# A change to a kernel

A Trainium2 kernel in raw Bass. Each change is traced through the code before it is run; then its result is given, and at the end why.

## The inputs

From the reference program:

~~~python
D_MODEL = 1024
BATCH = 1
SEQ = 256
DEPTH = 1
HEAD_DIM = 64
ATTN_HEADS_PER_GROUP = 8
DILATED_GROUPS = ((128, 1), (512, 4), (2048, 16))
N_GROUPS = 3
ATTN_WIDTH = ATTN_HEADS_PER_GROUP * HEAD_DIM
N_ATTN_HEADS = N_GROUPS * ATTN_HEADS_PER_GROUP
QBLOCK = 128
N_BUCKETS = 32
MAX_DISTANCE = 2048
RWKV_HEADS = 8
RWKV_HEAD_SIZE = 64
RWKV_WIDTH = RWKV_HEADS * RWKV_HEAD_SIZE
DECAY_LORA = 64
AAA_LORA = 64
GN_EPS = 64e-5
RMS_EPS = 1e-6
QKV_COLS = 3 * N_GROUPS * ATTN_WIDTH
OFF_ATTN_GATE = QKV_COLS
OFF_RWKV = OFF_ATTN_GATE + ATTN_WIDTH
RWKV_SHIFT_COLS = 3 * RWKV_WIDTH + DECAY_LORA + AAA_LORA
OFF_RWKV_GATE = OFF_RWKV + RWKV_SHIFT_COLS
OFF_MERGE = OFF_RWKV_GATE + RWKV_WIDTH
IN_COLS = OFF_MERGE + 2 * D_MODEL
MIX_WIDTH = D_MODEL
HYENA_WIDTH = MIX_WIDTH // 2
HYENA_ORDER = 2
HYENA_GROUPS = 8
SHORT_CONV_WIDTH = 3
FILTER_EMB_DIM = 33
FILTER_BANDS = (FILTER_EMB_DIM - 1) // 2
FILTER_HIDDEN = 64
DECAY_TARGET = 1e-2
FAST_DECAY_PCT = 0.3
ATTN_HEADS = 4
def setup_inputs(seed=0):
    out = dict(first_inputs(seed))
    for name, value in second_inputs(seed + 1).items():
        if name != "x":
            out[name + "_2"] = value
    return out
def setup_inputs(seed=0):
    import zlib
    import numpy as np
    out = dict(_drawn_inputs(seed))
    spreads = {}
    factors = {'rwkv_ln_b': 5.019,
     'conv_b_2': 2.732,
     'filt_b1_2': 3.309,
     'filt_b2_2': 3.254,
     'filt_freq_2': 5.897,
     'hyena_norm_g_2': 5.452,
     'lambda_q2_2': 8.0,
     'lambda_k2_2': 8.0,
     'subln_g_2': 6.777,
     'ffn_norm_g_2': 5.143,
     'final_norm_g_2': 2.839}
    for name, (base, spread) in spreads.items():
        noise = np.random.default_rng([zlib.crc32(name.encode()), seed]).standard_normal(out[name].shape)
        drawn = base * np.exp(spread * noise) if base else spread * noise
        out[name] = jnp.asarray(drawn.astype(out[name].dtype))
    for name, factor in factors.items():
        out[name] = (out[name] * factor).astype(out[name].dtype)
    return out
~~~

## The kernel

This version passes the check below. Parts that the changes do not touch are left out, as marked.

~~~python
import itertools
from contextlib import ExitStack
import concourse.bass as bass
from concourse import mybir
F32 = mybir.dt.float32
ALU = mybir.AluOpType
ACT = mybir.ActivationFunctionType
AX = mybir.AxisListType
P = 128
T = 256
TT = T // P
D = 1024
KC = D // P
HD = 64
NG, NH = 3, 8
CH = 64
# ... lines 17 to 44 left out
def spread(x, axis, n):
    dims = [list(d) for d in x.ap]
    dims.insert(axis, [0, n])
    return bass.AP(x.tensor, x.offset, dims)
# ... lines 49 to 52 left out
def constants():
# ... lines 54 to 106 left out
    first = (np.arange(128) > 0).astype(np.float32)[:, None]
    c["c_dist"] = np.concatenate([dist.reshape(2, 128, 256).transpose(1, 0, 2).reshape(128, 512), first], axis=1)
    c["c_slots"] = np.concatenate([np.tile(np.arange(1, 33)[None], (128, 1)), np.ones((128, 128)), i[None] < i[:, None]], axis=1)
    return {k: np.ascontiguousarray(v, dtype=np.float32) for k, v in c.items()}
def program(nc, A, out):
    ctx = ExitStack()
    with ctx:
# ... lines 114 to 116 left out
        arena = ctx.enter_context(nc.sbuf_tensor("arena", [P, ARENA], F32))
        psum = ctx.enter_context(nc.psum_tensor("psum", [P, 8, 512], F32))
        bias_rows = nc.dram_tensor("bias_rows", (NG * NH, 640), F32, kind="Internal").ap()
# ... lines 120 to 166 left out
        ident, anti = csq[:, 0:128], csq[:, 128:256]
# ... lines 168 to 215 left out
        UPR = region(F0 + 5882, 12, 2, P + 2)
# ... lines 217 to 223 left out
        first = region(F0 + 17194, 1)
# ... lines 225 to 242 left out
        E, CAP, FF = 16, 32, 2816
# ... lines 244 to 276 left out
        HT = region(F0 + 3834, FPP, CAP)
        HP = region(F0 + 4538, FPP, CAP)
        YS = region(F0 + 3834, 2, QUARTER)[:, :, 0:512]
        XC = region(F0 + 5242, KC, CAP)
        og4 = region(F0 + 5498, TT, 4 * CAP)
        ohot = region(F0 + 5754, TT, CAP)
        assert F0 + 5754 + TT * CAP <= F0 + 5888
# ... lines 284 to 289 left out
        picks = region(R0 + 128, CAP + T)
        slotsr, before = picks[:, 0:CAP], picks[:, CAP:CAP + T]
        rank = region(R0 + 416, TT, E)
        OC = region(R0 + 448, TT, P)
        SQJ = [region(R0 + 448, 512), region(F0 + 7936, 512)]
        beaten = region(R0 + 448, TT, T)
# ... lines 296 to 302 left out
        stat = small[:, 256:280]
        NHALF = small[:, 16:32]
        aff = small[:, 280:312].rearrange("p (a e) -> p a e", a=TT)
        S = {}
# ... lines 307 to 321 left out
        for name in ["r_in", "n3_tr", "n3_evac", "n3_evac2", "r_mm", "r_neg", "r_exp", "aff_ready", "aff_tr", "rank_ready",
# ... lines 323 to 405 left out
        def _(sp):
            for a in range(TT):
                sp.dma_start(xres[:, a, :], A["x"][a * P:a * P + P, :]).then_inc(S[f"tile{a}_moved"], 16)
            for n, (name, src) in enumerate(blocks[:-1]):
# ... lines 410 to 412 left out
                if name[0:2] == "up":
                    dst = wb_up[(n + 1) % NB]
                else:
                    dst = wb[(n + 1) % NB][:, :, 0:src.shape[2]]
                sp.dma_start(dst, src).then_inc(wload[(n + 1) % NB], 16)
# ... lines 418 to 420 left out
            def second_out(n, name, src):
                count, value = released[blocks[n - NB][0]]
                sp.wait_ge(count, value)
                sp.dma_start(wb[(n + 1) % NB], src).then_inc(wload[(n + 1) % NB], 16)
# ... lines 425 to 445 left out
        def _(pool):
# ... lines 447 to 463 left out
            for r in range(4):
                src = bass.AP(bias_rows.tensor, r, [[4, 64], [640, NH], [1, T]])
                o = 64 * (r % 2)
                pool.dma_start(bias[o:o + 64, r // 2, :, 0:T], src).then_inc(S["bias_in"], 16)
                for g in (1, 2):
                    src = bass.AP(bias_rows.tensor, g * NH * 640 + 512, [[1, 64], [640, NH], [1, 64]])
                    c0 = T + 64 * (g - 1)
                    pool.dma_start(bias[o:o + 64, r // 2, :, c0:c0 + 64], src).then_inc(S["bias_in"], 16)
# ... lines 472 to 492 left out
            def power(count, dst, src, n):
                pool.wait_ge(S["mean_in"], count)
                nc.gpsimd.tensor_tensor(dst, src, NHALF[:, 0:n], ALU.pow).then_inc(S["root_in"], 1)
# ... lines 496 to 505 left out
            for a in range(TT):
                pool.wait_ge(S["mean_in"], 11 + a)
                nc.gpsimd.tensor_tensor(stat[:, 6 + a:7 + a], stat[:, 4 + a:5 + a], NHALF[:, 0:1], ALU.pow).then_inc(S["rs_ready"], 1)
# ... lines 509 to 515 left out
        def _(act):
# ... lines 517 to 521 left out
            for a in range(TT):
                act.wait_ge(S[f"tile{a}_moved"], 16)
                act.activation(hn[:, a, :], xres[:, a, :], ACT.Square, accum_out=small[:, a:a + 1]).then_inc(S["sq_sum"], 1)
# ... lines 525 to 529 left out
            def evac(j):
                act.wait_ge(S["proj_ready"], j + 1)
                blk, c, rhs, dst, scale = tiles[j]
                src = psum[:, bank_of(j), 0:T if rhs is not None else 512]
                if j >= G_TILE:
                    act.activation(dst, src, ACT.Tanh, scale=scale).then_inc(S["proj_evac"], 1)
                elif j >= Z_TILE:
                    act.activation((ZR if blk == "rgate" else ZA)[:, c, :], src, ACT.Tanh, scale=0.5)
                    act.activation(dst, src, ACT.Copy).then_inc(S["proj_evac"], 1)
                else:
                    if blk in ("q0", "q1", "q2", "k1", "k2"):
                        src, dst = src.rearrange("p (j r) -> p r j", r=4), dst.rearrange("p (r j) -> p r j", r=4)
                    act.activation(dst, src, ACT.Copy, scale=scale).then_inc(S["proj_evac"], 1)
# ... lines 543 to 594 left out
            def exponents(n):
                i = n % 2
                act.wait_ge(S["neg_max"], n + 1)
                for e in range(2):
                    act.activation(LG[:, i, e, :], LG[:, i, e, :], ACT.Exp, bias=small[:, 232 + 2 * i + e:233 + 2 * i + e],
                                   accum_out=small[:, 236 + 2 * i + e:237 + 2 * i + e]).then_inc(S["expd"], 1)
# ... lines 601 to 611 left out
            def out1_square(i):
                act.wait_ge(S["out1_mm"], i + 1)
                act.activation(SQ[:, i // 2, 512 * (i % 2):512 * (i % 2) + 512], psum[:, i, :], ACT.Square, accum_out=small[:, 96 + i if i < 2 else 106 + i:97 + i if i < 2 else 107 + i]).then_inc(S["sq_sum"], 1)
            def x1_square(a):
                for n in range(2):
                    act.wait_ge(S["x1_ready"], 2 * a + n + 1)
                    act.activation(SQ[:, a, 512 * n:512 * n + 512], xres[:, a, 512 * n:512 * n + 512], ACT.Square,
                                   accum_out=small[:, 112 + 2 * a + n:113 + 2 * a + n]).then_inc(S["sq_sum"], 1)
            def h2_right(a, bank):
                act.wait_ge(S["n2_tr"], 2 * a + 2)
                for k in range(4, KC):
                    act.activation(h2T[:, k, a * P:a * P + P], psum[:, bank, (k - 4) * P:(k - 3) * P], ACT.Copy, scale=col("attn_g", k)).then_inc(S["n2_evac"], 1)
# ... lines 624 to 643 left out
            def evac2(j):
# ... lines 645 to 647 left out
                if name[0:2] == "hy":
                    f = 4 * int(name[2]) + c
                    src = psum[:, b, 0:T].rearrange("p (h t) -> p h t", h=2)
                    act.activation(UPR[:, f, :, 1:P + 1], src, ACT.Copy)
# ... lines 652 to 676 left out
            def exponents2(n):
                act.wait_ge(S["l2_neg"], n + 1)
                for c in range(2):
                    act.activation(LG2[:, n % 2, c, :], LG2[:, n % 2, c, :], ACT.Exp, bias=small[:, 176 + 2 * (n % 2) + c:177 + 2 * (n % 2) + c],
                                   accum_out=small[:, 180 + 2 * (n % 2) + c:181 + 2 * (n % 2) + c]).then_inc(S["l2_exp"], 1)
# ... lines 682 to 699 left out
            def square2(count, a, n):
# ... lines 701 to 703 left out
                act.activation(SQJ[n], xres[:, a, 512 * n:512 * n + 512], ACT.Square,
                               accum_out=stat[:, 2 * a + n:2 * a + n + 1]).then_inc(S["sq_sum"], 1)
            def square2_half(n):
# ... lines 707 to 709 left out
                act.activation(SQJ[1][:, n * T:n * T + T], xres[:, 1, 512 + n * T:512 + n * T + T], ACT.Square,
                               accum_out=stat[:, c:c + 1]).then_inc(S["sq_sum"], 1)
            def router_exp(a):
                act.wait_ge(S["r_neg"], a + 1)
                act.activation(aff[:, a, :], psum[:, 2 - a, 0:E], ACT.Exp, bias=stat[:, 10 + a:11 + a], scale=stat[:, 6 + a:7 + a],
                               accum_out=stat[:, 12 + a:13 + a]).then_inc(S["r_exp"], 1)
            def x_turned(count, bank, a, k0, k1):
                act.wait_ge(S["n3_tr"], count)
                act.activation(xT[:, k0:k1, a * P:a * P + P], psum[:, bank, 0:(k1 - k0) * P].rearrange("p (k t) -> p k t", t=P), ACT.Copy).then_inc(S["n3_evac"], 1)
# ... lines 719 to 728 left out
            for e in range(E):
                gate, up = banks(e)
# ... lines 731 to 741 left out
            for i, q in enumerate((0, 2, 1, 3)):
                act.wait_ge(S["sc_mm"], E + i)
                act.activation(junk[:, 512 * q:512 * q + 512], psum[:, 4 + q, :], ACT.Square, accum_out=small[:, 224 + q:225 + q]).then_inc(S["sq3_sum"], 1)
# ... lines 745 to 750 left out
        def _(pe):
# ... lines 752 to 756 left out
            for a in range(TT):
                pe.wait_ge(S["hn_ready"], a + 1)
                for k in range(KC):
                    bank = 4 if a and k >= 6 else 2 * a + k // 4
                    last = nc.tensor.transpose(psum[:, bank, (k % 4) * P:(k % 4) * P + P], hn[:, a, k * P:k * P + P], ident)
# ... lines 762 to 765 left out
            def project(j, k0=0, k1=KC):
                blk, c, rhs, dst, scale = tiles[j]
                if k0 == 0:
# ... lines 769 to 773 left out
                    if rhs is hR or rhs is None:
                        pe.wait_ge(S["ones_set"], 2)
                    before = [i for i in range(j) if bank_of(i) == bank_of(j)]
                    if before:
                        pe.wait_ge(S["proj_evac"], before[-1] + 1)
                o = psum[:, bank_of(j), 0:T]
                for k in range(k0, k1):
                    if rhs is not None:
# ... lines 782 to 788 left out
                if k1 == KC:
# ... lines 790 to 821 left out
            for w, src in enumerate((BT, KT, prT[:, 8:12, :])):
# ... lines 823 to 826 left out
                for c in range(NCH):
                    for h in range(NH):
                        r, f, o, at = 64 * (h % 2), h // 2, side(h), (2 * c + h // 4) * CH
                        last = mm(psum[o:o + 64, 2 * w + h % 2, at:at + CH], src[r:r + 64, f, c * CH:c * CH + CH], ident[r:r + 64, r:r + 64], start=True, stop=True)
# ... lines 831 to 834 left out
            for cp in range(2):
# ... lines 836 to 838 left out
                for c in (2 * cp, 2 * cp + 1):
                    for bank, src in ((0, BT), (2, KT)):
                        for h in range(NH):
                            r, f, o, q = 64 * (h % 2), h // 2, side(h), (2 * (c % 2) + h // 4) * 128
                            ar = AR[r:r + 64, f, c, :, :].rearrange("p a b -> p (a b)")
                            last = mm(psum[o:o + 64, bank + h % 2, q:q + 128], src[r:r + 64, f, c * CH:c * CH + CH], ar, start=True, stop=True)
# ... lines 845 to 955 left out
            for c in range(NCH):
                a = c // 2
                for f in range(FT):
                    o, at, q = 64 * (f % 2), a * T + f // 2 * P + c % 2 * CH, c % 2 * T + f // 2 * P
                    last = nc.tensor.transpose(psum[:, 4 + f % 2, at:at + CH], Y[o:o + 64, a, q:q + P], ident[o:o + 64, o:o + 64])
# ... lines 961 to 979 left out
            def turned(n):
# ... lines 981 to 983 left out
                for e in range(2):
                    for i in range(3):
                        last = nc.tensor.transpose(psum[:, 4 + e, i * P:i * P + P], LG[:, n % 2, e, i * P:i * P + P], ident)
# ... lines 987 to 1038 left out
            def out1(i, k0=0, k1=KC):
                name = f"out{i % 2}"
                a = i // 2
                if k0 == 0:
                    weights_in(pe, name)
                for k in range(k0, k1):
# ... lines 1045 to 1047 left out
                if k1 == KC:
# ... lines 1049 to 1056 left out
            def h2_turn(a, bank):
                pe.wait_ge(S["hn_ready"], 3 + a)
                for k in range(KC):
                    last = nc.tensor.transpose(psum[:, bank + k // 4, (k % 4) * P:(k % 4) * P + P], hn2[:, a, k * P:k * P + P], anti if a else ident)
                    if k % 4 == 3:
                        last.then_inc(S["n2_tr"], 1)
            def spectrum(i, bank, src):
                for o in range(2):
                    for a in range(1):
                        last = mm(psum[:, bank + o, :], filt[:, i, :], src[:, o, :], start=True, stop=True)
# ... lines 1067 to 1097 left out
            def project2(j, k0=0, k1=KC, t0=0, t1=T):
                name, c = tiles2[j]
                if k0 == 0:
# ... lines 1101 to 1105 left out
                for k in range(k0, k1):
# ... lines 1107 to 1110 left out
                if k1 == KC and t1 == T:
                    last.then_inc(S["p2_ready"], 1)
            def u_turn(g, count, bank):
                pe.wait_ge(S["u_conv"], count)
                for a in range(TT):
                    for f in range(4):
                        last = nc.tensor.transpose(psum[:, bank + a, f * P:f * P + P], UC[:, 4 * g + f, a * P:a * P + P], ident)
                    last.then_inc(S["u_tr"], 1)
            def forward(n, c):
# ... lines 1120 to 1124 left out
                for part in range(2):
                    for j in range(2):
                        last = mm(psum[:, (2 if c else 6) + part, j * T:j * T + T], fwd[:, part, j, :], ZZ[:, c, part, :], start=True, stop=True)
                last.then_inc(S["z_mm"], 1)
            def inverse(n, c):
                pe.wait_ge(S["spec"], 2 * n + c + 1)
                for part in range(2):
                    for j in range(2):
                        last = mm(psum[:, 4 + c, part * T:part * T + T], inv[:, part, j, :], SPY[:, c, part, j * T:j * T + T], start=(j == 0), stop=(j == 1))
# ... lines 1134 to 1181 left out
            def out2(i, k0, k1):
                name = f"out2_{i // 2}"
                a = i % 2
                if k0 == 0:
                    weights_in(pe, name)
                for k in range(k0, k1):
                    last = mm(psum[:, i, :], mixT[:, k, a * P:a * P + P], block_of(name)[:, k, :], start=(k == 0), stop=(k == KC - 1))
                if k1 == KC:
# ... lines 1190 to 1195 left out
            for f in range(4):
                for a in range(TT):
                    o = (f % 2) * T + a * P
                    last = nc.tensor.transpose(psum[:, 2 + f // 2, o:o + P], ZN[:, a, f * P:f * P + P], anti if a else ident)
# ... lines 1200 to 1204 left out
                elif n == 4:
                    pe.wait_ge(S["p2_evac"], N2)
                    out2(0, 0, 4)
                elif n == 5:
                    out2(2, 0, 4)
                    logits2(7)
                elif n == 6:
                    out2(1, 0, 3)
                else:
                    out2(1, 3, 4)
            def o_turn(a, bank):
                pe.wait_ge(S["o2_norm"], a + 1)
                for f in range(4):
                    last = nc.tensor.transpose(psum[:, bank, f * P:f * P + P], OA[:, a, f, :], anti if a else ident)
                last.then_inc(S["m2_tr"], 1)
            project2(17)
            pe.wait_ge(S["m_evac"], 4)
            for n in range(8):
                if n < 6:
                    logits2(n + 1)
                h, tile = UNITS2[n]
                pe.wait_ge(S["l2_prob"], n + 1)
                if n:
                    pe.wait_ge(S["l2_turned"], n)
                for s in range(TT):
                    last = nc.tensor.transpose(psum[:, 3, s * P:s * P + P], LG2[:, n % 2, 0, s * P:s * P + P], ident)
                last.then_inc(S["l2_tr"], 1)
                filler(n)
                pe.wait_ge(S["l2_turned"], n + 1)
                for s in range(TT):
                    last = mm(psum[:, 6 + tile, h * P:h * P + P], PT2[:, n % 2, s, :], v2[:, s, h * P:h * P + P], start=(s == 0), stop=(s == 1))
                last.then_inc(S["o2_mm"], 1)
            def out2_last(n, k0, k1):
                if n and k0 == 0:
                    pe.wait_ge(S["o2_sb"], 2)
                for k in range(k0, k1):
                    last = mm(psum[:, 7 if n else 3, 0:T], mixT[:, k, P:2 * P], block_of("out2_1")[:, k, n * T:n * T + T], start=(k == 0), stop=(k == KC - 1))
                if k1 == KC:
                    last.then_inc(S["x2_mm"], 1)
            out2_last(0, 0, 4)
            o_turn(0, 4)
            out2_last(1, 0, 4)
            pe.wait_ge(S["m_evac"], 5)
            out2(0, 4, 8)
            o_turn(1, 5)
            out2(2, 4, 8)
            pe.wait_ge(S["m2_evac"], 1)
            def x_turn(bank, a, k0, k1):
                for k in range(k0, k1):
                    last = nc.tensor.transpose(psum[:, bank, (k - k0) * P:(k - k0) * P + P], xres[:, a, k * P:k * P + P], ident)
                last.then_inc(S["n3_tr"], 1)
            def router(a, k0, k1):
                for k in range(k0, k1):
                    last = mm(psum[:, 2 - a, 0:E], xT[:, k, a * P:a * P + P], wr[:, k, :], start=(k == 0), stop=(k == KC - 1))
                if k1 == KC:
                    last.then_inc(S["r_mm"], 1)
            out2(1, 4, 8)
            pe.wait_ge(S["x2_ready"], 2)
            x_turn(4, 0, 0, 4)
            x_turn(5, 0, 4, 8)
            pe.wait_ge(S["x2_ready"], 3)
            x_turn(6, 1, 0, 4)
            out2_last(0, 4, 8)
            pe.wait_ge(S["n3_evac"], 2)
            pe.wait_ge(S["g_scaled"], 1)
            router(0, 0, 8)
            out2_last(1, 4, 8)
            pe.wait_ge(S["x2_ready"], 4)
            x_turn(4, 1, 4, 6)
            pe.wait_ge(S["n3_evac"], 3)
            router(1, 0, 2)
            pe.wait_ge(S["x2_ready"], 5)
            x_turn(0, 1, 6, 8)
            router(1, 2, 4)
            pe.wait_ge(S["n3_evac2"], 1)
            router(1, 4, 6)
            pe.wait_ge(S["n3_evac2"], 2)
            router(1, 6, 8)
            def warm(n):
                for _ in range(n):
# ... lines 1285 to 1291 stand in the diff
                pe.wait_ge(S["rank_ready"], 1)
                pe.wait_ge(S["xc_ready"], 1)
                for a in range(TT):
                    last = nc.tensor.transpose(psum[:, 6, a * E:a * E + E], work[0][0:E, a * P:a * P + P], ident[0:E, 0:E])
                last.then_inc(S["rank_tr"], 1)
            seen = [0]
            def arrive(pos):
# ... lines 1299 to 1309 stand in the diff
                arrive(pos + FF)
                k, b = i % 8, banks(e)[i // 8]
                for n in range(2):
                    for j in range(4):
                        o = spot(pos) + j * QUARTER + n * HALFQ
                        last = mm(psum[32 * j:32 * j + CAP, b + n, 0:HALFQ], XC[:, k, :], region(o, HALFQ), start=(k == 0), stop=(k == KC - 1))
                last.then_inc(S["piece_used"], 1)
            def scatter(e):
                for n in range(2):
                    for a in range(TT):
                        if e == E - 1:
                            pe.wait_ge(S["y3_sb"], E)
                            if n:
                                pe.wait_ge(S["y3b_sb"], 1)
                        last = mm(psum[:, 4 + 2 * a + n, :], OC[:, a, :], YS[:, 1 - n, :], start=(e == 0), stop=(e == E - 1))
                        if e == E - 1 or a + n == 2:
                            last.then_inc(S["sc_mm"], 1)
            def residual():
                pe.wait_ge(S["root_in"], 11)
                for q in range(4):
# ... lines 1330 to 1340 stand in the diff
                    gather(0, 5, 6, 8)
            for e in range(E):
                gate, up = banks(e)
                if e:
                    pe.wait_ge(S["xc_ready"], 4 + e)
                for i in range(0 if e else 4, 16):
                    if e == 0 and i in (4, 6):
                        pe.wait_ge(S["xc_ready"], i // 2 + 1)
                    product(e, i)
                    if e == 0 and i == 7:
                        rank_turn()
                pe.wait_ge(S["h_ready"], e + 1)
                pe.wait_ge(S["og_ready"], e + 1)
                for a in range(TT):
                    last = nc.tensor.transpose(psum[:, up + 1, a * P:a * P + P], og4[:, a, :], ident)
                last.then_inc(S["o_tr"], 1)
                if e < E - 1:
                    pe.wait_ge(S["ohot_ready"], e + 2)
                    gather(e + 1, up, 0, 8)
                for i in range(FPP):
                    g = i % 4
                    for n in range(2):
                        pos = e * 3 * MAT + 2 * MAT + i * D + n * 512
                        arrive(pos + 512)
                        last = mm(psum[32 * g:32 * g + CAP, gate + 1 - n, :], HT[:, i, :], region(spot(pos), 512), start=(i < 4), stop=(i >= FPP - 4))
                        if pos + 512 in marks:
                            last.then_inc(S["piece_used"], 1)
                pe.wait_ge(S["oc_ready"], e + 1)
                if e == 0:
                    pe.wait_ge(S["xc_ready"], 4)
                if e < E - 1:
                    pe.wait_ge(S["y3_sb"], e + 1)
                if e == E - 2:
                    residual()
                scatter(e)
        @block.vector
        def _(dve):
            V = nc.vector
            link = Line(dve, S["dve_line"])
            def evacuated(a, k0, k1):
                V.tensor_tensor(hT[:, k0:k1, a * P:a * P + P], psum[:, 2 * a + k0 // 4, 0:(k1 - k0) * P].rearrange("p (k t) -> p k t", t=P),
                                spread(col("pre_g", k0, k1 - k0), 2, P), ALU.mult).then_inc(S["h_evac"], 1)
            V.memset(blank, 0.0).then_inc(S["blank_set"], 1)
            for a in range(TT):
                dve.wait_ge(S["sq_sum"], a + 1)
                V.tensor_scalar(small[:, 2 + a:3 + a], small[:, a:a + 1], 1.0 / D, 1e-6, ALU.mult, ALU.add).then_inc(S["mean_in"], 1)
            for a in range(TT):
                dve.wait_ge(S["root_in"], a + 1)
                V.tensor_scalar(hn[:, a, :], xres[:, a, :], small[:, 4 + a:5 + a], None, ALU.mult).then_inc(S["hn_ready"], 1)
            dve.wait_ge(S["first_params"], 32)
            dve.wait_ge(S["hT_ready"], 1)
            evacuated(0, 0, 4)
            dve.wait_ge(S["hT_ready"], 3)
            evacuated(1, 0, 4)
            dve.wait_ge(S["hT_ready"], 4)
            evacuated(1, 4, 6)
            V.tensor_scalar(small[:, 16:24], cols[:, COLS["w0"][0]:COLS["a0"][1]], 0.5, None, ALU.mult)
            dve.wait_ge(S["bias_mm"], 1)
            V.tensor_tensor(brow[0:24, 0:512], psum[0:24, 6, :], maskT[0:24, 0:512], ALU.add).then_inc(S["bias_row"], 1)
            V.tensor_tensor(brow[0:24, 512:640], psum[0:24, 7, 0:128], maskT[0:24, 512:640], ALU.add).then_inc(S["bias_row"], 1)
            def token_shift(i):
                n, t0 = (4, (5, 1, 9)[i]) if i < 3 else (1, 0)
                dve.wait_ge(S["proj_evac"], t0 + n)
                src = prT[:, 4 * i:4 * i + n, :]
                V.tensor_scalar(SHIFT[:, 0:n, 0:1], src[:, :, 0:1], -1.0, None, ALU.mult)
                link(V.tensor_tensor(SHIFT[:, 0:n, 1:T], src[:, :, 0:T - 1], src[:, :, 1:T], ALU.subtract))
                for f in range(n):
                    last = V.scalar_tensor_tensor(src[:, f, :], SHIFT[:, f, :], col("mix", 4 * i + f), src[:, f, :], ALU.mult, ALU.add)
                return last
            token_shift(3).then_inc(S["low_in"], 1)
            dve.wait_ge(S["more_params"], 32)
            r4, k4 = prT[:, 0:4, :], prT[:, 4:8, :]
            dve.wait_ge(S["lowexp"], 1)
            link(V.tensor_scalar(LD, LD, -0.5 * E_HALF, -0.5 * E_HALF, ALU.mult, ALU.add))
            link(V.tensor_scalar(AA, AA, 0.5, 0.5, ALU.mult, ALU.add))
            for f in range(FT):
                last = V.tensor_tensor_scan(CS[:, f, :], CSTART, LD[:, f, :], 0.0, ALU.mult, ALU.add)
            link(last)
            V.tensor_tensor(LD, CS, LD, ALU.subtract).then_inc(S["cs_ready"], 1)
# ... lines 1420 to 1451 left out
            def masked(dst, cp, bank, off, step, mask):
                src = psum[:, bank:bank + 2, :].rearrange("p b (q w) -> p b q w", w=step)[:, :, 0:4, off:off + CH]
                return V.tensor_tensor(dst[:, :, 4 * cp:4 * cp + 4, :], src, spread(spread(mask, 1, 4), 1, 2), ALU.mult)
            for cp in range(2):
# ... lines 1456 to 1462 left out
                V.tensor_tensor(mMTfar[:, 4 * cp:4 * cp + 4, :], far_side, spread(US2, 1, 4), ALU.mult)
# ... lines 1464 to 1467 left out
            def over(mask):
                return spread(mask, 1, 16)
# ... lines 1470 to 1475 left out
            link(V.tensor_tensor(mMTfar, mMTfar, spread(I64, 1, NH), ALU.add))
# ... lines 1477 to 1490 left out
            for c in range(NCH):
# ... lines 1492 to 1503 left out
                V.tensor_tensor(ST, ST, spread(PC[:, :, c], 2, CH), ALU.mult).then_inc(S["s_done"], 1)
# ... lines 1505 to 1516 left out
            link(V.tensor_tensor(Y3, Y3, spread(mu, 2, HD), ALU.subtract))
# ... lines 1518 to 1522 left out
            link(V.tensor_tensor(Y3, Y3, spread(rs, 2, HD), ALU.mult))
            dve.wait_ge(S["rows_in"], 32)
            Y4 = Y.rearrange("p a (c w) -> p (a c) w", c=2)
            link(V.tensor_tensor(Y4, Y4, spread(rows[:, 0:AW // 2], 1, NCH), ALU.mult))
            link(V.tensor_tensor(Y4, Y4, spread(rows[:, AW // 2:AW], 1, NCH), ALU.add))
            link(V.tensor_tensor(T3, TV.rearrange("p a (h v) -> p (a h) v", h=NH), spread(small[:, 48:64], 2, HD), ALU.mult))
# ... lines 1529 to 1600 left out
            def filter_taps(i):
# ... lines 1602 to 1605 left out
                if a == 0:
                    link(V.scalar_tensor_tensor(fB, psum[:, b + 1, :], first, decay[:, a, :], ALU.mult, ALU.mult))
# ... lines 1608 to 1638 left out
            def h2_left(a, bank):
                dve.wait_ge(S["n2_tr"], 2 * a + 1)
                V.tensor_tensor(h2T[:, 0:4, a * P:a * P + P], psum[:, bank, :].rearrange("p (k t) -> p k t", k=4),
                                spread(col("attn_g", 0, 4), 2, P), ALU.mult).then_inc(S["n2_evac2"], 1)
# ... lines 1643 to 1666 left out
            def convolved(j0):
                f0 = 4 * int(tiles2[j0][0][2]) + tiles2[j0][1]
                dve.wait_ge(S["p2_evac"], j0 + 2)
                up = UPR[:, f0:f0 + 2, :, :]
                V.tensor_copy(up[:, :, 0, P + 1:P + 2], up[:, :, 1, P:P + 1])
                link(V.tensor_copy(up[:, :, 1, P + 1:P + 2], up[:, :, 0, P:P + 1]))
# ... lines 1673 to 1686 left out
            def scaled(n, c):
                link(V.tensor_tensor(ZU[:, c, :, :], ZZ[:, c, :, :], spread(skip[:, n, c * T:c * T + T], 1, 2), ALU.mult))
# ... lines 1689 to 1733 left out
            scaled(0, 0)
            scaled(0, 1)
            convolved(4)
            scales(1)
            multiplied(0, 0)
            multiplied(0, 1)
            convolved(6)
            gates(0)
            conv_end(0, 0)
            convolved(8)
            conv_end(0, 1)
            dve.wait_ge(S["zz_ready"], 3)
            scaled(1, 0)
            scaled(1, 1)
            multiplied(1, 0)
            convolved(10)
            multiplied(1, 1)
            gates(1)
            conv_end(1, 0)
            conv_end(1, 1)
            g3 = lambda x: x.rearrange("p a (h v) -> p a h v", v=64)
            sums = small[:, 144:160].rearrange("p (a h) -> p a h", a=TT)
            for c in range(2):
                dve.wait_ge(S["z_sq"], c + 1)
                last = V.tensor_reduce(sums[:, :, 4 * c:4 * c + 4], g3(half(ZQ, c)), AX.X, ALU.add)
            link(last)
            V.tensor_scalar(small[:, 144:160], small[:, 144:160], 1.0 / 64, 1e-6, ALU.mult, ALU.add).then_inc(S["mean_in"], 1)
            dve.wait_ge(S["root_in"], 8)
            roots = small[:, 160:176].rearrange("p (a h) -> p a h", a=TT)
            V.tensor_tensor(g3(ZN), g3(ZF), spread(roots, 3, 64), ALU.mult).then_inc(S["hy_norm"], 1)
            dve.wait_ge(S["lam_exp"], 1)
            link(V.tensor_tensor(small[:, 142:143], small[:, 140:141], small[:, 141:142], ALU.subtract))
            link(V.tensor_scalar(small[:, 142:143], small[:, 142:143], 0.2, None, ALU.add))
            link(V.tensor_scalar(small[:, 143:144], col("subln"), 0.8, None, ALU.mult))
            def biased2(n):
                (h, tile), i = UNITS2[n], n % 2
                dve.wait_ge(S["l2_mm"], n + 1)
                if n >= 2:
                    dve.wait_ge(S["l2_tr"], n - 1)
                L = LG2[:, i, :, :]
                link(V.scalar_tensor_tensor(L, spread(dist[:, tile * T:tile * T + T], 1, 2), -(2.0 ** (-2.0 * (h + 1))),
                                            psum[:, 4:6, 0:T], ALU.mult, ALU.add))
                V.tensor_reduce(small[:, 176 + 2 * i:178 + 2 * i], L, AX.X, ALU.max, negate=True).then_inc(S["l2_neg"], 1)
            def o_mean(a):
                dve.wait_ge(S["o2_sq"], a + 1)
                s = small[:, 192 + 4 * a:196 + 4 * a]
                link(V.tensor_reduce(s, OSQ[:, a], AX.X, ALU.add))
                V.tensor_scalar(s, s, 1.0 / P, 1e-6, ALU.mult, ALU.add).then_inc(S["mean_in"], 1)
            def o_scaled(a):
                dve.wait_ge(S["root_in"], 9 + a)
                V.tensor_tensor(OA[:, a], OA[:, a], spread(small[:, 208 + 4 * a:212 + 4 * a], 2, P), ALU.mult).then_inc(S["o2_norm"], 1)
            biased2(0)
            for n in range(8):
                i = n % 2
                L = LG2[:, i, :, :]
                dve.wait_ge(S["l2_exp"], 2 * n + 2)
                link(V.reciprocal(small[:, 184:186], small[:, 180 + 2 * i:182 + 2 * i]))
                link(V.tensor_tensor(small[:, 185:186], small[:, 185:186], small[:, 142:143], ALU.mult))
                link(V.tensor_scalar(L[:, 1, :], L[:, 1, :], small[:, 185:186], None, ALU.mult))
                V.scalar_tensor_tensor(L[:, 0, :], L[:, 0, :], small[:, 184:185], L[:, 1, :], ALU.mult, ALU.subtract).then_inc(S["l2_prob"], 1)
                if n < 7:
                    biased2(n + 1)
                dve.wait_ge(S["l2_tr"], n + 1)
                V.tensor_copy(PT2[:, i, :, :], psum[:, 3, 0:T].rearrange("p (s t) -> p s t", s=TT)).then_inc(S["l2_turned"], 1)
                if n == 6:
                    o_mean(0)
            o_scaled(0)
            o_mean(1)
            o_scaled(1)
            dve.wait_ge(S["m2_tr"], 2)
            V.tensor_scalar(mixT[:, 4:KC, P:2 * P], psum[:, 5, :].rearrange("p (f t) -> p f t", f=4), small[:, 143:144], None, ALU.mult).then_inc(S["m2_evac"], 1)
            dve.wait_ge(S["r_in"], 32)
            V.tensor_tensor(wr, wr, spread(col("ffn_g", 0, 8), 2, E), ALU.mult).then_inc(S["g_scaled"], 1)
            def residual(count, i):
                dve.wait_ge(S["x2_mm"], count)
                x = xres[:, i % 2, 512 * (i // 2):512 * (i // 2) + 512]
                V.tensor_tensor(x, psum[:, i, :], x, ALU.add).then_inc(S["x2_ready"], 1)
            def inverse_rms(a):
                dve.wait_ge(S["sq_sum"], 15 if a else 12)
# ... lines 1813 to 1822 stand in the diff
                link(V.tensor_reduce(stat[:, 8 + a:9 + a], psum[:, 2 - a, 0:E], AX.X, ALU.max, negate=True))
                V.tensor_tensor(stat[:, 10 + a:11 + a], stat[:, 8 + a:9 + a], stat[:, 6 + a:7 + a], ALU.mult).then_inc(S["r_neg"], 1)
            def shares(a):
                dve.wait_ge(S["r_exp"], a + 1)
                link(V.reciprocal(stat[:, 14 + a:15 + a], stat[:, 12 + a:13 + a]))
                V.tensor_scalar(aff[:, a, :], aff[:, a, :], stat[:, 14 + a:15 + a], None, ALU.mult).then_inc(S["aff_ready"], 1)
            residual(1, 0)
            residual(2, 2)
            residual(3, 1)
            inverse_rms(0)
            def last_residual(n):
                dve.wait_ge(S["x2_mm"], 4 + n)
                x = xres[:, 1, 512 + n * T:512 + n * T + T]
                V.tensor_tensor(x, psum[:, 7 if n else 3, 0:T], x, ALU.add).then_inc(S["x2_ready"], 1)
            def last_turned(n):
                dve.wait_ge(S["n3_tr"], 4 + n)
                V.tensor_copy(xT[:, 4 + 2 * n:6 + 2 * n, P:2 * P], psum[:, 0 if n else 4, 0:2 * P].rearrange("p (k t) -> p k t", t=P)).then_inc(S["n3_evac2"], 1)
            last_residual(0)
            top_logit(0)
            dve.wait_ge(S["sq_sum"], 14)
            link(V.tensor_tensor(stat[:, 21:22], stat[:, 2:3], stat[:, 3:4], ALU.add))
            last_residual(1)
            last_turned(0)
            last_turned(1)
            inverse_rms(1)
# ... lines 1848 to 1863 stand in the diff
                    link(V.max(top8[0:E, :], src))
                    dst = work[i % 2][0:E, :]
                    link(V.match_replace(dst, top8[0:E, :], src, -1.0))
                    src = dst
                sel, run = work[0][0:E, :], affT[0:E, :]
                link(V.tensor_scalar(sel, src, 0.0, None, ALU.is_lt))
                link(V.tensor_tensor_scan(run, spread(before[0:E, 0], 1, T), sel, 0.0, ALU.mult, ALU.add))
                V.tensor_tensor(sel, sel, run, ALU.mult).then_inc(S["rank_ready"], 1)
            def chosen(e):
                for a in range(TT):
# ... lines 1874 to 1881 stand in the diff
            def gathered(count, bank, k0, k1):
                dve.wait_ge(S["x_gather"], count)
                V.tensor_tensor(XC[:, k0:k1, :], psum[:, bank, 0:(k1 - k0) * CAP].rearrange("p (k c) -> p k c", c=CAP),
                                spread(col("ffn_g", k0, k1 - k0), 2, CAP), ALU.mult).then_inc(S["xc_ready"], 1)
            def weighed(e):
                for a in range(TT):
                    last = V.tensor_scalar(og4[:, a, :].rearrange("p (r c) -> p r c", r=4), spread(slotsr, 1, 4), rank[:, a, e:e + 1], aff[:, a, e:e + 1],
# ... lines 1889 to 1898 stand in the diff
            chosen(1)
            for e in range(E):
                gate, up = banks(e)
                dve.wait_ge(S["g_expd"], e + 1)
                link(V.tensor_scalar(GE, GE, 1.0, None, ALU.add))
                link(V.reciprocal(GE, GE))
                ge = GE.rearrange("p (n x) -> p n x", n=2)
                link(V.tensor_tensor(ge, psum[:, gate:gate + 2, 0:HALFQ], ge, ALU.mult))
                dve.wait_ge(S["piece_used"], used_at(e * 3 * MAT + 2 * MAT))
                hp = HP.rearrange("p i (n q) -> p n q i", n=2)
                split = lambda x: x.rearrange("p n (q i) -> p n q i", i=FPP)
                link(V.tensor_tensor(hp, split(psum[:, up:up + 2, 0:HALFQ]), split(ge), ALU.mult))
                V.transpose(HT.rearrange("p i c -> p (i c)"), HP.rearrange("p i c -> p (i c)")).then_inc(S["h_ready"], 1)
# ... lines 1912 to 1918 stand in the diff
            dve.wait_ge(S["piece_used"], used_at(E * 3 * MAT))
            V.tensor_copy(YS[:, 0, :], psum[:, banks(E - 1)[0], :]).then_inc(S["y3b_sb"], 1)
            def last_mean(a):
                dve.wait_ge(S["sq3_sum"], 3 + a)
                s = small[:, 228 + a:229 + a]
                link(V.tensor_tensor(s, small[:, 224 + 2 * a:225 + 2 * a], small[:, 225 + 2 * a:226 + 2 * a], ALU.add))
                V.tensor_scalar(s, s, 1.0 / D, 1e-6, ALU.mult, ALU.add).then_inc(S["mean_in"], 1)
            def gained(i, q):
                a, n = q // 2, q % 2
                dve.wait_ge(S["sq3_sum"], i + 1)
                V.tensor_tensor(XG[:, a, 512 * n:512 * n + 512], psum[:, 4 + q, :], finalg[:, 512 * n:512 * n + 512], ALU.mult).then_inc(S["gain_done"], 1)
            dve.wait_ge(S["r_in"], 48)
            gained(0, 0)
            gained(1, 2)
            last_mean(0)
            gained(2, 1)
            last_mean(1)
            gained(3, 3)
            dve.wait_ge(S["root_in"], 13)
            dve.wait_ge(S["gain_done"], 4)
            for n in range(2):
                x = XG[:, 1, 512 * n:512 * n + 512]
                V.tensor_scalar(x, x, small[:, 231:232], None, ALU.mult).then_inc(S["out_ready"], 1)
def kernel(**inputs):
    import numpy as _np
    import concourse.bacc as _bacc
    from concourse import mybir as _mybir
    from concourse.bass_utils import run_bass_kernel_spmd as _run
    i = {k: _np.asarray(v) for k, v in inputs.items()}
    pc = lambda a: a.reshape(-1, 128).T
    by_eight = lambda a: a.reshape(128, 8)
    dealt = lambda a: a.reshape(-1, 128, 8).transpose(0, 2, 1).reshape(-1, 1024)
    half = lambda a: _np.concatenate([a.reshape(-1, 1), a.reshape(-1, 1)])
    cols = _np.concatenate([by_eight(i["pre_norm_gain"]), pc(i["rwkv_shift_mix"]), pc(i["rwkv_w0"]), pc(i["rwkv_a0"]), pc(i["rwkv_k_k"]),
                            pc(i["rwkv_k_a"]), pc(i["rwkv_r_k"]), by_eight(i["attn_norm_g_2"]), pc(i["conv_w_2"]), pc(i["conv_b_2"]),
                            pc(i["subln_g_2"]), by_eight(i["ffn_norm_g_2"]), pc(i["hyena_norm_g_2"]), half(i["filt_b1_2"]),
                            half(i["filt_b2_2"]), half(i["filt_freq_2"])], axis=1)
    by_side = _np.stack([i[n].reshape(2, 2, 128).transpose(1, 0, 2) for n in ("rwkv_ln_w", "rwkv_ln_b")], axis=1)
    rows = _np.concatenate([dealt(i["post_norm_gain"]).reshape(-1), by_side.reshape(-1)] + [i[n].reshape(-1) for n in ("hyena_skip_2", "final_norm_g_2",
                                                       "lambda_q1_2", "lambda_k1_2", "lambda_q2_2", "lambda_k2_2")])
    arrays = {"x": dealt(i["x"][0]), "cols": cols, "rows": rows, "low_up": _np.concatenate([i["rwkv_w_up"][0], i["rwkv_a_up"][0]]),
              "rel_bias": i["rel_bias"], "w_in": i["w_in"][0], "w_up_attn": i["w_up_attn"][0], "w_up_rwkv": i["w_up_rwkv"][0],
              "w_out": dealt(i["w_out"][0]), "w_in_2": i["w_in_2"][0], "w_out_2": dealt(i["w_out_2"][0]), "filt_w1": i["filt_w1_2"][0],
              "filt_w2": i["filt_w2_2"][0], "filt_w3": i["filt_w3_2"][0], "w_router": i["w_router_2"][0],
              "w_gate": i["w_gate_2"][0], "w_up": i["w_up_2"][0], "w_down": i["w_down_2"][0]}
    arrays.update(constants())
    nc = _bacc.Bacc("TRN2", target_bir_lowering=False, num_devices=1, dynamic_dma_scratch_size=2048)
    A, feed = {}, {}
    for name, a in arrays.items():
        a = _np.ascontiguousarray(a)
        feed["in_" + name] = a
        A[name] = nc.dram_tensor("in_" + name, a.shape, _mybir.dt.from_np(a.dtype), kind="ExternalInput").ap()
    out = nc.dram_tensor("out_0", (T, D), F32, kind="ExternalOutput").ap()
    program(nc, A, out)
    r = _run(nc, [feed], core_ids=[0])
    return r.results[0]["out_0"].reshape(1, T, D)
~~~

## The check

Each version is built for the chip and then run in the instruction-level simulator with its race detector on. The run must end, and the outputs must be finite and agree with the reference within bounds. A version can fail by a data race, a semaphore race, a deadlock, NaN or inf, wrong values, a read of memory that it has not written, or a refusal by the build. The simulator fills memory that was never written with NaN and refuses most reads of bytes that still belong to an earlier tile.

## Change 1, to the kernel above

~~~diff
--- before.py
+++ after.py
@@ -1285,7 +1285,7 @@
                     mm(psum[:, 3, 0:P], ident, ident, start=True, stop=True)
             for a in range(TT):
                 pe.wait_ge(S["aff_ready"], a + 1)
-                nc.tensor.transpose(psum[:, 5, a * P:a * P + P], spread(aff[:, a, 0], 1, P), ident).then_inc(S["aff_tr"], 1)
+                nc.tensor.transpose(psum[:, 0 if a else 5, 0:P], spread(aff[:, a, 0], 1, P), ident).then_inc(S["aff_tr"], 1)
                 nc.tensor.transpose(psum[0:E, 4, a * P:a * P + P], aff[:, a, :], ident).then_inc(S["aff_tr"], 1)
                 warm(7 if a else 4)
             def rank_turn():
@@ -1299,11 +1299,12 @@
                 while starts[seen[0]] < pos:
                     pe.wait_ge(arrived[seen[0] % NA], 16 * (seen[0] // NA + 1))
                     seen[0] += 1
-            def gather(e, bank, k0, k1):
+            def gather(e, bank, k0, k1, first=None):
                 for k in range(k0, k1):
                     for a in range(TT):
                         x = xres[:, a, k * P:k * P + P]
-                        last = mm(psum[:, bank, (k - k0) * CAP:(k - k0) * CAP + CAP], x, ohot[:, a, :], start=(a == 0), stop=(a == 1))
+                        o = (k - (k0 if first is None else first)) * CAP
+                        last = mm(psum[:, bank, o:o + CAP], x, ohot[:, a, :], start=(a == 0), stop=(a == 1))
                 last.then_inc(S["x_gather"], 1)
             def product(e, i):
                 pos = e * 3 * MAT + i * FF
@@ -1330,11 +1331,13 @@
                     mm(psum[:, 4 + q, :], ident, XN[:, q // 2, q % 2 * 512:q % 2 * 512 + 512], start=False, stop=False)
             pe.wait_ge(S["ohot_ready"], 1)
             gather(0, 6, 0, 2)
-            gather(0, 7, 2, 4)
+            gather(0, 7, 2, 3)
             for i in range(4):
                 if i % 2 == 0:
                     pe.wait_ge(S["xc_ready"], i // 2 + 1)
                 product(0, i)
+                if i == 0:
+                    gather(0, 7, 3, 4, first=2)
                 if i == 1:
                     gather(0, 4, 4, 6)
                 if i == 3:
@@ -1813,10 +1816,10 @@
                 one, other = (20, 21) if a else (0, 1)
                 link(V.tensor_tensor(stat[:, 4 + a:5 + a], stat[:, one:one + 1], stat[:, other:other + 1], ALU.add))
                 V.tensor_scalar(stat[:, 4 + a:5 + a], stat[:, 4 + a:5 + a], 1.0 / D, 1e-6, ALU.mult, ALU.add).then_inc(S["mean_in"], 1)
-            def ties(a):
-                n = (a + 1) * P
-                link(V.scalar_tensor_tensor(beaten[:, 1, 0:n], psum[:, 5, 0:n], aff[:, a, 0:1], before[:, T - n:T], ALU.is_equal, ALU.mult,
-                                            accum_out=stat[:, 17 + 2 * a:18 + 2 * a]))
+            def counted(a, tile, op, column, part):
+                src = psum[:, 0 if tile else 5, 0:P]
+                weight = before[:, P:T] if op == ALU.is_equal else spread(before[:, 0], 1, P)
+                return V.scalar_tensor_tensor(beaten[:, part // 2, part % 2 * P:part % 2 * P + P], src, aff[:, a, 0:1], weight, op, ALU.mult, accum_out=stat[:, column:column + 1])
             def top_logit(a):
                 dve.wait_ge(S["r_mm"], a + 1)
                 dve.wait_ge(S["rs_ready"], a + 1)
@@ -1848,16 +1851,12 @@
             shares(0)
             top_logit(1)
             dve.wait_ge(S["aff_tr"], 1)
-            ties(0)
+            counted(0, 0, ALU.is_equal, 16, 0)
+            link(counted(0, 0, ALU.is_gt, 17, 1))
             shares(1)
-            def first_rank(a):
-                mine, ahead = aff[:, a, 0:1], stat[:, 16 + 2 * a:18 + 2 * a]
-                last = V.scalar_tensor_tensor(beaten[:, 0], psum[:, 5, 0:T], mine, spread(before[:, 0], 1, T), ALU.is_gt, ALU.mult, accum_out=ahead[:, 0:1])
-                if a:
-                    ties(a)
-                else:
-                    link(last)
-                link(V.scalar_tensor_tensor(rank[:, a, 0:1], ahead[:, 0:1], 1.0, ahead[:, 1:2], ALU.add, ALU.add))
+            link(V.scalar_tensor_tensor(rank[:, 0, 0:1], stat[:, 16:17], 1.0, stat[:, 17:18], ALU.add, ALU.add))
+            dve.wait_ge(S["aff_ready"], 2)
+            counted(1, 0, ALU.is_ge, 18, 2)
             def other_ranks():
                 src = affT[0:E, :]
                 for i in range(CAP // 8):
@@ -1874,8 +1873,12 @@
                     last = V.tensor_scalar(ohot[:, a, :], slotsr, rank[:, a, e:e + 1], stat[:, 6 + a:7 + a], ALU.is_equal, ALU.mult)
                 last.then_inc(S["ohot_ready"], 1)
             dve.wait_ge(S["aff_tr"], 3)
-            first_rank(0)
-            first_rank(1)
+            counted(0, 1, ALU.is_gt, 19, 0)
+            counted(1, 1, ALU.is_gt, 22, 1)
+            link(counted(1, 1, ALU.is_equal, 23, 3))
+            V.tensor_tensor(rank[:, 0, 0:1], rank[:, 0, 0:1], stat[:, 19:20], ALU.add)
+            link(V.tensor_tensor(stat[:, 22:23], stat[:, 22:23], stat[:, 18:19], ALU.add))
+            link(V.scalar_tensor_tensor(rank[:, 1, 0:1], stat[:, 22:23], 1.0, stat[:, 23:24], ALU.add, ALU.add))
             chosen(0)
             dve.wait_ge(S["aff_tr"], 4)
             link(V.tensor_copy(affT[0:E, :], psum[0:E, 4, 0:T]))
@@ -1889,10 +1892,10 @@
                                            ALU.is_equal, ALU.mult)
                 last.then_inc(S["og_ready"], 1)
             gathered(1, 6, 0, 2)
-            gathered(2, 7, 2, 4)
+            gathered(3, 7, 2, 4)
             weighed(0)
-            gathered(3, 4, 4, 6)
-            gathered(4, 5, 6, 8)
+            gathered(4, 4, 4, 6)
+            gathered(5, 5, 6, 8)
             other_ranks()
             dve.wait_ge(S["rank_tr"], 1)
             link(V.tensor_copy(rank[:, :, 1:E], psum[:, 6, 0:TT * E].rearrange("p (a e) -> p a e", a=TT)[:, :, 1:E]))
@@ -1912,7 +1915,7 @@
                 dve.wait_ge(S["o_tr"], e + 1)
                 V.tensor_copy(OC.rearrange("p a t -> p (a t)"), psum[:, up + 1, 0:T]).then_inc(S["oc_ready"], 1)
                 if e < E - 1:
-                    gathered(5 + e, up, 0, 8)
+                    gathered(6 + e, up, 0, 8)
                     weighed(e + 1)
                 if e < E - 2:
                     chosen(e + 2)
~~~

### Trace

**Step 1. Hunks in order.**
- PE transposes: tile 1's row of expert-0 affinities moves from bank 5 columns 128:256 to bank 0 columns 0:128. Tile 0 stays in bank 5 columns 0:128. `aff_tr` increments keep their count.
- `gather` gains `first`, an origin for the column offset in the bank.
- The start of expert 0: `gather(0, 7, 2, 4)` splits into `gather(0, 7, 2, 3)` and, after `product(0, 0)`, `gather(0, 7, 3, 4, first=2)`. `x_gather` gains one increment.
- `ties` becomes `counted`: 128-wide comparisons writing quarters of `beaten` and a chosen `stat` column.
- The DVE code around `shares(1)`: `first_rank` goes; tile-0 comparisons come earlier, and a wait on `aff_ready` 2 appears.
- After `aff_tr` 3: three comparisons and three sums, using `stat` columns 19, 22, 23.
- `gathered` counts become 1, 3, 4, 5 and `6 + e`.

**Step 2. Is bank 0 free when the transpose of tile 1 writes it?** Its last use is `x_turn(0, 1, 6, 8)`, read by `last_turned(1)` on DVE, which increments `n3_evac2` to 2. PE runs `pe.wait_ge(S["n3_evac2"], 2)` before `router(1, 6, 8)`, which precedes the transposes. The older content, out2 tile 0, was read by `residual(1, 0)`, before the `x2_ready` count of 5 that PE awaits. `router` uses banks 2 and 1, and `warm` bank 3. Bank 0 is free.

**Step 3. Can PE write a bank that DVE reads at that time?** The Trainium skill says that two engines on one PSUM bank and quadrant collide even at different columns. `aff_tr` reaches 1 at bank 5, 2 at bank 4, 3 at bank 0, 4 at bank 4.
- From `aff_tr` 1 DVE reads bank 5 in `counted(0, 0, ...)` twice; PE then writes bank 4 and bank 3.
- `shares(1)` releases PE through `aff_ready` 2. PE then writes bank 0 while `counted(1, 0, ALU.is_ge, 18, 2)` reads bank 5. These are different banks, which is what the move provides.
- From `aff_tr` 3 DVE reads bank 0 while PE writes bank 4, then bank 3.
- ACT's `router_exp(1)` reads bank 1 only.

No pairing shares a bank.

**Step 4. Does a later PE write reach bank 0 or 5 too soon?** Expert products use `banks(e)`, whose definition is left out, and bank 0 may be among them. PE first passes `pe.wait_ge(S["ohot_ready"], 1)`. That increment comes from `chosen(0)`, behind the linked rank sums and all reads of banks 0 and 5 on the in-order DVE. `gather(0, 5, 6, 8)` is later still. The order holds.

**Step 5. Rank arithmetic.** `before` is ones in columns 0:128 and `j < p` in 128:256. Rank should be 1 plus the greater ones plus the equal ones earlier.
- Tile 0: column 16 has equals within the tile under the triangle `before[:, P:T]`; 17 has greater within the tile; 19 has greater in tile 1. The sum is 16 + 1 + 17 + 19. Tile 1 has no earlier tokens, so no equals belong there.
- Tile 1: column 18 has `is_ge` against tile 0, whose tokens are all earlier, so greater plus equal; 22 greater within; 23 equal under the triangle. The sum is 22 + 18 + 1 + 23.

Operand order is `src op mine`, as in the removed `is_gt` line. The sums equal the old ones exactly, as counts are small integers.

**Step 6. Which source does each call use?** `counted(a, tile, ...)` has `src = psum[:, 0 if tile else 5, 0:P]`, so `counted(1, 0, ...)` reads tile 0 and `counted(0, 1, ...)` reads tile 1, matching the transposes. `mine` is `aff[:, a, 0:1]`. Source, weight and destination are each 128 by 128; only one tensor input lies in PSUM, which VectorE allows.

**Step 7. Same-engine reads after writes.** The skill warns that VectorE's drain does not protect a following read.
- Columns 16 and 17: the second `counted` is linked, and the first precedes it in a strict FIFO.
- `aff[:, 1, 0:1]`: `shares(1)` increments `aff_ready` unlinked, and `dve.wait_ge(S["aff_ready"], 2)` stands before `counted(1, 0, ...)`.
- `rank[:, 0, 0:1]` is linked, then updated after the link on column 23's `counted`, which also covers 18, 19 and 22.
- The update of rank 0 is unlinked, but two linked instructions follow it before `chosen(0)`. The sum in column 22 is linked before rank 1 uses it.

Link's class body is left out; its use throughout is a wait on the instruction given.

**Step 8. `beaten` and `stat` extents.** Parts 0 to 3 fall at [0, 0:128], [0, 128:256], [1, 0:128], [1, 128:256] of a 2 by 256 region, inside it. Parts 0 and 1 are rewritten later, after links. `SQJ[0]` shares these 512 columns; `inverse_rms(1)` awaited `sq_sum` 15, so ACT's squares are over. `OC` is written much later on DVE itself. `stat` is 24 columns, so 22 and 23 are the last two and `aff` starts at column 280. Printed users take 0 to 15, 20 and 21. The column `c` in `square2_half` is left out, but those writes are over by `sq_sum` 15.

**Step 9. Could the `aff` or `before` reads be of unwritten bytes?** `before` comes with `picks`, already read at this place by the removed `ties(0)`; the load itself is left out. Column 0 lies in the same constant `c_slots`. `aff[:, 0, 0]` was written before `aff_ready` 1, which the transpose awaited.

**Step 10. `x_gather` counts.** PE issues: bank 6 gives 1; bank 7 k=2 gives 2; after `product(0, 0)` bank 7 k=3 gives 3; bank 4 gives 4; bank 5 gives 5; `gather(1, ...)` gives 6. `gathered(1)`, `gathered(3, 7, 2, 4)`, `(4, 4, ..)`, `(5, 5, ..)`, and `6 + e`: 6 at e=0, 13 at e=7, 20 at e=14, while `gather(15)` is the 20th increment. They agree. Nobody now waits for 2, which is harmless.

**Step 11. Deadlock across the split?** `product(0, 0)` needs `xc_ready` 1, from `gathered(1)`, which needs only `x_gather` 1. Then k=3 is gathered, `product(0, 1)` uses k=1 only, and `product(0, 2)` awaits `xc_ready` 2 from `gathered(3)`. `gathered` still increments `xc_ready` four times before expert 1, so `4 + e` stands. The chain has no cycle in the printed lines.

**Step 12. Bank 7 contents.** With `first=2`, k=3 gives o = 32, so columns 32:64, as `gathered(3, 7, 2, 4)` reads 0:64. The k=3 start clears written bits of the bank, not data, and the k=2 pair is complete, so its values survive. With `first=None` the offsets are the old ones. DVE does not touch bank 7 before count 3.

**Step 13. Is `ohot` still expert 0's at the delayed gather?** `chosen(1)` overwrites it only after `gathered(5, 5, 6, 8)`, hence after all five gathers. In the loop `chosen(e + 2)` follows `gathered(6 + e)`, after `gather(e + 1)`. The buffer is safe.

**Step 14. Weighing.** No fault was found. The riskiest new access is DVE's read of bank 5 in `counted(1, 0, ...)` while PE writes tile 1's row, and `psum[:, 0 if a else 5, 0:P]` closes it. The remaining doubt lies in left-out lines, such as an unseen waiter on `x_gather`. The forecast is a pass.

Verdict before the run: it passes the check (chance of passing: 90 in 100).

### Result

The version passed the check. It also gave the right result on a Trainium2 chip.

## Why change 1 passed

A near version failed with a data race:

~~~text
RaceCondition: Single-core race (core 0)
WRITE(arena) without proper synchronization with prior op WRITE(arena) which is DVE instruction #463, but this WRITE is only synchronized with DVE instructions through #461.
[cut]
~~~

From that version to this one:

~~~diff
--- before.py
+++ after.py
@@ -1817,8 +1817,8 @@
                 link(V.tensor_tensor(stat[:, 4 + a:5 + a], stat[:, one:one + 1], stat[:, other:other + 1], ALU.add))
                 V.tensor_scalar(stat[:, 4 + a:5 + a], stat[:, 4 + a:5 + a], 1.0 / D, 1e-6, ALU.mult, ALU.add).then_inc(S["mean_in"], 1)
-            def counted(a, tile, op, column):
+            def counted(a, tile, op, column, part):
                 src = psum[:, 0 if tile else 5, 0:P]
                 weight = before[:, P:T] if op == ALU.is_equal else spread(before[:, 0], 1, P)
-                return V.scalar_tensor_tensor(beaten[:, tile, 0:P], src, aff[:, a, 0:1], weight, op, ALU.mult, accum_out=stat[:, column:column + 1])
+                return V.scalar_tensor_tensor(beaten[:, part // 2, part % 2 * P:part % 2 * P + P], src, aff[:, a, 0:1], weight, op, ALU.mult, accum_out=stat[:, column:column + 1])
             def top_logit(a):
                 dve.wait_ge(S["r_mm"], a + 1)
@@ -1852,10 +1852,10 @@
             top_logit(1)
             dve.wait_ge(S["aff_tr"], 1)
-            counted(0, 0, ALU.is_equal, 16)
-            link(counted(0, 0, ALU.is_gt, 17))
+            counted(0, 0, ALU.is_equal, 16, 0)
+            link(counted(0, 0, ALU.is_gt, 17, 1))
             shares(1)
             link(V.scalar_tensor_tensor(rank[:, 0, 0:1], stat[:, 16:17], 1.0, stat[:, 17:18], ALU.add, ALU.add))
             dve.wait_ge(S["aff_ready"], 2)
-            counted(1, 0, ALU.is_ge, 18)
+            counted(1, 0, ALU.is_ge, 18, 2)
             def other_ranks():
                 src = affT[0:E, :]
@@ -1874,7 +1874,7 @@
                 last.then_inc(S["ohot_ready"], 1)
             dve.wait_ge(S["aff_tr"], 3)
-            counted(0, 1, ALU.is_gt, 19)
-            counted(1, 1, ALU.is_gt, 22)
-            link(counted(1, 1, ALU.is_equal, 23))
+            counted(0, 1, ALU.is_gt, 19, 0)
+            counted(1, 1, ALU.is_gt, 22, 1)
+            link(counted(1, 1, ALU.is_equal, 23, 3))
             V.tensor_tensor(rank[:, 0, 0:1], rank[:, 0, 0:1], stat[:, 19:20], ALU.add)
             link(V.tensor_tensor(stat[:, 22:23], stat[:, 22:23], stat[:, 18:19], ALU.add))
~~~

The place easiest to break is the throwaway output of `counted` in `beaten`, written by DVE calls with no `link` between them. The message gives the rule: a DVE write must be synchronized with an earlier write of the same bytes, even one by DVE itself. The skill pages printed here state a missing-semaphore hazard for VectorE reads after writes, not for this pair of writes.

In the near version the output was `beaten[:, tile, 0:P]`, so calls with the same `tile` shared bytes. Columns 16 and 17 both wrote tile 0's block with no link between; columns 19, 22 and 23 all wrote tile 1's. The message names `arena` and DVE #463, synchronized only through #461, but not the pair; likely it is the first one met, columns 16 and 17.

The passing version writes `beaten[:, part // 2, part % 2 * P:part % 2 * P + P]`. Parts 0 and 1 are disjoint; `link(counted(0, 0, ALU.is_gt, 17, 1))` stands before the later writes of parts 0 and 1; parts 2 and 3 are each written once by these calls. The accumulators go to separate `stat` columns, and `dve.wait_ge(S["aff_ready"], 2)` covers the shares of tile 1. The near version on a chip: not run; harm there is not shown.

The trace in hindsight. Step 8 decided it: four disjoint parts, with 0 and 1 rewritten after a link. Step 14 named the bank 5 read as riskiest, whereas the near run broke on `beaten`.

Step 12 is false in "DVE does not touch bank 7 before count 3": `last_residual(1)` reads `psum[:, 7 if n else 3, 0:T]` earlier. PE waits for `x2_ready` 5 before its later gathers, so the conclusion stands.

The recounts of `x_gather` (5 at the start, 20 at e = 14) and the `stat` width of 24 hold. Steps 4, 7, 8 and 9 rested partly on left-out lines: `banks`, `Line`, the column `c`, the load of `picks`. The pass settles the doubt about an unseen `x_gather` waiter for this build.

To carry over. When one linked VectorE operation is split into several unlinked ones, check that their discarded outputs, not only their accumulators, go to disjoint bytes, or that a wait stands before any byte is written again.
